# A change to a kernel

A Trainium2 kernel in raw Bass. Each change is traced through the code before it is run; then its result is given, and at the end why.

## The inputs

From the reference program:

~~~python
D_MODEL = 1024
BATCH = 1
SEQ = 1024
DEPTH = 1
DEC_BATCH = 8
DEC_SEQ = 16
PAST_LEN = 256
CHUNK = 64
RET_HEADS = 8
RET_DK = 64
RET_DV = 64
ATT_HEADS = 8
ATT_KV_HEADS = 2
ATT_HD = 64
IDX_HEADS = 8
IDX_DIM = 64
TOPK_MAX = 256
N_BUCKETS = 32
MAX_DISTANCE = 128
D_FF = 4 * D_MODEL
Q_BLOCK = 128
ROPE_BASE = 10000.0
EPS = 1e-6
RET_W = RET_HEADS * RET_DV
ATT_W = ATT_HEADS * ATT_HD
MIX_W = RET_W + ATT_W
SPLIT_SIZES = [RET_HEADS * RET_DK, RET_HEADS * RET_DK, RET_W, RET_W,
               ATT_W, ATT_KV_HEADS * ATT_HD, ATT_KV_HEADS * ATT_HD,
               IDX_HEADS * IDX_DIM, IDX_DIM, IDX_HEADS]
D_IN = sum(SPLIT_SIZES)
SPLIT_OFFSETS = [int(o) for o in np.cumsum(SPLIT_SIZES)[:-1]]
kernel_name = "hybrid_retention_dsa_stream_step"
_drawn_inputs = setup_inputs
def setup_inputs(seed: int = 0) -> dict:
    key = jax.random.key(seed)
    ks = jax.random.split(key, 16)
    nrm = lambda k, shape, s: jax.random.normal(k, shape, jnp.float32) * s
    return {
        "x_prompt": nrm(ks[0], (BATCH, SEQ, D_MODEL), 1.0),
        "x_sample": nrm(ks[1], (DEC_BATCH, DEC_SEQ, D_MODEL), 1.0),
        "state_ret": nrm(ks[2], (DEPTH, DEC_BATCH, RET_HEADS, RET_DK, RET_DV), 1.0),
        "cache_k": nrm(ks[3], (DEPTH, DEC_BATCH, PAST_LEN, ATT_KV_HEADS, ATT_HD), 1.0),
        "cache_v": nrm(ks[4], (DEPTH, DEC_BATCH, PAST_LEN, ATT_KV_HEADS, ATT_HD), 1.0),
        "cache_kidx": nrm(ks[5], (DEPTH, DEC_BATCH, PAST_LEN, IDX_DIM), 1.0),
        "w_in": nrm(ks[6], (DEPTH, D_MODEL, D_IN), D_MODEL ** -0.5),
        "w_out": nrm(ks[7], (DEPTH, MIX_W, D_MODEL), MIX_W ** -0.5),
        "w_up": nrm(ks[8], (DEPTH, D_MODEL, D_FF), D_MODEL ** -0.5),
        "w_down": nrm(ks[9], (DEPTH, D_FF, D_MODEL), D_FF ** -0.5),
        "g_pre_mix": 1.0 + nrm(ks[10], (DEPTH, D_MODEL), 0.05),
        "g_post_mix": 1.0 + nrm(ks[11], (DEPTH, D_MODEL), 0.05),
        "g_pre_ffn": 1.0 + nrm(ks[12], (DEPTH, D_MODEL), 0.05),
        "g_post_ffn": 1.0 + nrm(ks[13], (DEPTH, D_MODEL), 0.05),
        "rel_bias": nrm(ks[14], (N_BUCKETS, ATT_HEADS), 0.5),
    }
def setup_inputs(seed=0):
    import zlib
    import numpy as np
    out = dict(_drawn_inputs(seed))
    spreads = {}
    factors = {}
    for name, (base, spread) in spreads.items():
        noise = np.random.default_rng([zlib.crc32(name.encode()), seed]).standard_normal(out[name].shape)
        drawn = base * np.exp(spread * noise) if base else spread * noise
        out[name] = __import__('jax').numpy.asarray(drawn.astype(out[name].dtype))
    for name, factor in factors.items():
        out[name] = (out[name] * factor).astype(out[name].dtype)
    return out
~~~

## The kernel

This version passes the check below. Parts that the changes do not touch are left out, as marked.

~~~python
from collections import namedtuple
from contextlib import ExitStack
import concourse.bass as bass
from concourse import mybir
from concourse.alu_op_type import AluOpType as ALU
import numpy as np
ACT = mybir.ActivationFunctionType
AX = mybir.AxisListType
F32 = mybir.dt.float32
F32R = mybir.dt.float32r
I32 = mybir.dt.int32
F16 = mybir.dt.float16
# ... lines 13 to 15 left out
DC = D // P
SEQ, STREAMS, NEW, PAST = 1024, 8, 16, 256
PT = SEQ // P
TILES = PT + 1
TOK = TILES * P
HEADS, HD = 8, 64
# ... lines 22 to 25 left out
LS = PAST + NEW
# ... lines 27 to 40 left out
Q_ORDER = [PT] + list(range(PT))
# ... lines 42 to 44 left out
def constants():
# ... lines 46 to 50 left out
    pos = np.concatenate([np.arange(SEQ), PAST + np.tile(np.arange(NEW), STREAMS)]).astype(f)
# ... lines 52 to 79 left out
    c["own"] = (i[:, None] // NEW == np.arange(STREAMS)[None, :]).astype(f)
    sp = np.zeros((P, 240))
    sp[i, 112 + i % NEW] = 1
    c["spread"] = sp.astype(f)
    fo = np.zeros((P, STREAMS, P))
    for s in range(STREAMS):
        fo[:, s, :] = (i[:, None] // NEW == s) & (i[:, None] % NEW == i[None, :] % NEW)
    c["fold"] = fo.astype(f)
    rel = np.arange(TOEP) - LS
# ... lines 89 to 101 left out
    for n, t in enumerate(SELECTED):
        k, keys = (TOPK_S, LS) if t == PT else (TOPK, P * (t + 1))
# ... lines 104 to 109 left out
def hybrid_layer_kernel(nc, a, o):
# ... lines 111 to 127 left out
    with ExitStack() as top:
# ... lines 129 to 133 left out
        def alloc(ctx, name, shape, dt=F32):
            return ctx.enter_context(nc.sbuf_tensor(name, shape, dt))
# ... lines 136 to 140 left out
        scores = alloc(phase_a, "scores", [P, first_key(PT) + LS])
        score = [scores[:, first_key(t):first_key(t + 1)] for t in range(PT)] + [scores[:, first_key(PT):]]
        xs = scores[:, first_key(PT) - 4 * D:first_key(PT)].rearrange("p (b d) -> p b d", b=4)
        akT = alloc(phase_a, "akT", [P, P])
        spare, bias_s = alloc(phase_a, "spare", [P, 2048]), alloc(phase_a, "bias_s", [P, LS])
        ring_scope = phase_a.enter_context(ExitStack())
        aS = [alloc(ring_scope, f"aS_{n}", [P, DC, P], F32R) for n in ("hi", "lo")]
        ring = WeightRing(nc, ring_scope, sem, w_in, stage)
# ... lines 149 to 152 left out
        index_block(nc, a, x_p, x_s, rows, sem, ident, a_tile, ring, akT, xs, score, iw_d, toep_d,
# ... lines 154 to 158 left out
        with ExitStack() as banks:
# ... lines 160 to 163 left out
            with ExitStack() as ctx:
                retention = retention_programs(nc, ctx, wide, narrow, a, sem, ident, a_tile, ring, score, spare, mix,
                                               aq_d, st_p, st_s)
            ring_scope.close()
            with ExitStack() as ctx:
                attention, mT = attention_programs(
                    nc, ctx, wide, narrow, a, sem, ident, ring, aq_d, akT, score, toep_d, spare, bias_s, mix,
# ... lines 171 to 219 left out
def repeated(ap, axis, n):
    ap = ap.unsqueeze(axis)
    shape = list(ap.shape)
# ... lines 223 to 226 left out
class WeightRing:
    def __init__(self, nc, ctx, sem, w_in, stage):
# ... lines 229 to 251 left out
        self.hi = ctx.enter_context(nc.sbuf_tensor("w_hi", [P, RING, 512], F32R))
        self.lo = ctx.enter_context(nc.sbuf_tensor("w_lo", [P, RING, 512], F32R))
# ... lines 254 to 263 left out
        for dst, src in b["pieces"](self.raw[:, j % 2], pair):
            sp.dma_start(dst, src).then_inc(self.raw_in[j % 2], 16)
    def _views(self, c):
        b = self.blocks[c // DC]
        raw = self.raw[:, (c // 2) % 2, c % 2, 0:b["cols"]]
        hi, lo = self.hi[:, c % RING, 0:b["cols"]], self.lo[:, c % RING, 0:b["cols"]]
        if b.get("regroup"):
            raw = raw.rearrange("p (g m d) -> p g m d", g=KV, d=HD)
            hi = hi.rearrange("p (m g d) -> p g m d", g=KV, d=HD)
            lo = lo.rearrange("p (m g d) -> p g m d", g=KV, d=HD)
        return raw, hi, lo
    def split_hi(self, act, c):
        raw, hi, _ = self._views(c)
        act.wait_ge(self.raw_in[(c // 2) % 2], self.arrived[c // 2])
        if c >= RING:
            b, d = divmod(c - RING, DC)
            if d < DC - 1:
                act.wait_ge(self.used, (DC - 1) * b + d + 1)
            else:
                act.wait_ge(*self.blocks[b]["through"])
        self.nc.scalar.activation(hi, raw, ACT.Copy).then_inc(self.hi_done, 1)
    def split_lo(self, pool, c):
        raw, hi, lo = self._views(c)
        pool.wait_ge(self.hi_done, c + 1)
        self.nc.gpsimd.tensor_tensor(lo, raw, hi.bitcast(F32), ALU.subtract).then_inc(self.lo_done, 1)
def columns(w, c0, c1):
    return lambda pair: w[pair * 256:(pair + 1) * 256, c0:c1].rearrange("(k p) n -> p k n", k=2)
def three_products(nc, out, lhs, rhs, first, last):
    nc.tensor.matmul(out, lhs[0], rhs[0], start=first, stop=False)
    nc.tensor.matmul(out, lhs[0], rhs[1], start=False, stop=False)
    return nc.tensor.matmul(out, lhs[1], rhs[0], start=False, stop=last)
def split_points(first, units):
    plan = {u: [] for u in range(units)}
    for c in range(4):
        plan[first + c].append(c)
    plan[units - 1] += [4, 5, 6, 7]
# ... lines 300 to 317 stand in the diff
            eb = lambda n, s, dt=F32: early.enter_context(nc.sbuf_tensor(n, s, dt))
            xn, junk, gain = eb("n_xn", [P, 2, D]), eb("n_junk", [P, D]), eb("n_gain", [P, D])
            onehot, rbias = eb("onehot", [BUCKETS, TOEP]), eb("rbias", [BUCKETS, HEADS])
        qs = sb("qs", [P, 2, HEADS, 2, HD], F32R)
        iqT = sb("iqT", [P, 2, HEADS, P], F32R)
        iqS = sb("iqS", [P, STREAMS, HEADS * NEW], F32R)
        toep, st = sb("toep", [HEADS, TOEP]), sb("n_st", [P, 4, TILES])
        ikT = [sb(f"ikT_{n}", [P, TOK], F32R) for n in ("hi", "lo")]
        iw = sb("iw", [P, TILES, HEADS])
        zs = sb("zs", [P, 2, Z_COLS])
        rl = sb("rl", [P, 3, 512])
        spread = sb("spread", [P, 240])
        past = sb("ix_past", [P, 2, 2, P])
        kiT = [sb(f"kiT_{n}", [P, 2, LS], F32R) for n in ("hi", "lo")]
        rls = sb("rls", [P, 2, LS])
        wT = sb("wT", [P, STREAMS])
        pj = [ctx.enter_context(nc.psum_tensor(f"ix_pj{i}", [P, 512], F32)) for i in range(2)]
        tq = [ctx.enter_context(nc.psum_tensor(f"ix_tq{i}", [P, 512], F32)) for i in range(2)]
        ix = [ctx.enter_context(nc.psum_tensor(f"ix_ps{i}", [P, 512], F32)) for i in range(3)]
        sm = ctx.enter_context(nc.psum_tensor("ix_sum", [P, 512], F32))
        const_in = sem("ix_const_in")
        proj, evac = sem("ix_proj"), sem("ix_evac")
        z_sb, z_out = sem("ix_z_sb"), [sem("ix_z_out0"), sem("ix_z_out1")]
        z_turned, z_kept, z_kept_lo = sem("ix_z_turned"), sem("ix_z_kept"), sem("ix_z_kept_lo")
        q_hi, q_lo, q_turned, q_kept = (sem(f"ix_q_{n}") for n in ("hi", "lo", "turned", "kept"))
        iw_out, wT_in = sem("ix_iw_out"), sem("ix_wT_in")
        scored, relued, added = sem("ix_scored"), sem("ix_relued"), sem("ix_added")
        past_in = [sem("ix_past_in0"), sem("ix_past_in1")]
        p_turned, p_kept, p_kept_lo, p_new = (sem(f"ix_p_{n}") for n in ("turned", "kept", "kept_lo", "new"))
        s_scored, s_weighted, s_summed = sem("ix_s_scored"), sem("ix_s_weighted"), sem("ix_s_summed")
        s_copied = sem("ix_s_copied")
        bias_in, toep_mm, toep_sb, toep_out = (sem(f"n_{n}") for n in ("bias_in", "toep_mm", "toep_sb", "toep_out"))
        norm_in, x_in = sem("n_const_in"), [sem(f"n_x_in{i}") for i in range(4)]
# ... lines 351 to 356 stand in the diff
            def rows_in(t):
                if t >= 4:
                    sp.wait_ge(scaled, t - 3)
                sp.dma_start(x[:, t % 4], rows(x_p, x_s, t)).then_inc(x_in[t % 4], 16)
            rows_in(0)
            sp.dma_start(gain[:], broadcast_row(a["g_pre_mix"])).then_inc(norm_in, 16)
            sp.dma_start(ident[:], a["ident"]).then_inc(norm_in, 16)
            rows_in(1)
            sp.dma_start(onehot[:], a["onehot"]).then_inc(bias_in, 16)
            sp.dma_start(rbias[:], a["rel_bias"]).then_inc(bias_in, 16)
            ring.load(sp, 0)
            ring.load(sp, 1)
            rows_in(2)
            ring.load(sp, 2)
            rows_in(3)
            ring.load(sp, 3)
            for t in range(4, TILES):
                rows_in(t)
            sp.dma_start(spread[:], a["spread"]).then_inc(const_in, 16)
            for j in (4, 5):
                ring.load(sp, j)
            def past_keys_in(s):
                if s >= 2:
                    sp.wait_ge(p_turned, s - 1)
                src = a["cache_kidx"][0, s].rearrange("(k p) d -> p k d", p=P)
                for b in range(2):
                    sp.dma_start(past[:, s % 2, :, 64 * b:64 * b + 64], src).then_inc(past_in[s % 2], 16)
            for t in range(TILES):
                if t in (3, 5):
                    ring.load(sp, 6 + (t == 5))
                if t >= PT - 1:
                    past_keys_in(t - PT + 1)
                sp.wait_ge(z_sb, t + 1)
                for lo, hi, pd, sd in ((0, 128, ck_pf, ck_sf), (128, 256, cv_pf, cv_sf),
                                       (256, 320, ci_pf, ci_sf)):
                    sp.dma_start(rows(pd, sd, t), zs[:, t % 2, lo:hi]).then_inc(z_out[t % 2], 16)
# ... lines 393 to 395 left out
            with nc.allow_non_contiguous_dma(reason="4 KB once"):
                for h in range(HEADS):
                    sp.dma_start(wT[NEW * h:NEW * (h + 1), :],
                                 iw_d[:, h].rearrange("(s i) -> i s", i=NEW)).then_inc(wT_in, 16)
            for j in range(8, 12):
                ring.load(sp, j)
            for s in range(2, STREAMS):
# ... lines 403 to 407 left out
        def _(act):
# ... lines 409 to 427 left out
            def keep_z(t):
                for c in plan[t]:
                    ring.split_hi(act, DC + c)
                act.wait_ge(proj, t + 1)
                if t >= 2:
                    act.wait_ge(z_out[t % 2], 48 * (t // 2))
                    act.wait_ge(z_turned, t - 1)
                nc.scalar.activation(zs[:, t % 2], pj[t % 2][:, 0:Z_COLS], ACT.Copy).then_inc(z_sb, 1)
                nc.scalar.mul(iw[:, t, :], pj[t % 2][:, Z_COLS - HEADS:Z_COLS],
                              float(HEADS ** -0.5)).then_inc(evac, 1)
            square(0)
            square(1)
            act.wait_ge(toep_mm, 1)
            nc.scalar.activation(toep[:], tq[1][0:HEADS, 0:TOEP], ACT.Copy).then_inc(toep_sb, 1)
            act.wait_ge(toep_sb, 1)
            act.dma_start(toep_d[:, :, 0:TOEP], repeated(toep[:], 1, NEW)).then_inc(toep_out, 16)
            for t in range(TILES + 3):
                if 1 <= t < TILES - 1:
                    square(t + 1)
                if t < TILES:
                    rows_hi(t)
                if t == 1:
                    for c in range(DC):
                        ring.split_hi(act, c)
                if 2 <= t < TILES + 2:
                    keep_z(t - 2)
                if t >= 3:
                    keep_turned(t - 3)
            def high(n):
                act.wait_ge(proj, TILES + n + 1)
                if n >= 2:
                    act.wait_ge(q_turned, n - 1)
                nc.scalar.activation(qs[:, n % 2, :, 0], pj[(TILES + n) % 2][:].rearrange(
                    "p (h d) -> p h d", h=HEADS), ACT.Copy).then_inc(q_hi, 1)
            def keep(n):
                act.wait_ge(q_turned, n + 1)
                for k in range(2):
                    heads = slice(4 * k, 4 * k + 4)
                    if QT[n] == PT:
# ... lines 467 to 474 stand in the diff
                act.wait_ge(p_turned, s + 1)
# ... lines 476 to 487 stand in the diff
                        if j >= 3:
                            act.wait_ge(added, j - 2)
                        nc.scalar.activation(rl[:, j % 3, 0:w], ix[j % 3][:, 0:w], ACT.Relu,
                                             scale=float(HD ** -0.5)).then_inc(relued, 1)
                if n < NQ:
                    high(n)
                if 1 <= n <= 4:
# ... lines 495 to 502 stand in the diff
                pool.wait_ge(squared, t + 1)
                nc.gpsimd.tensor_scalar(st[:, 1, t:t + 1], st[:, 0, t:t + 1], 1.0 / D, EPS,
                                        ALU.mult, ALU.add).then_inc(mean, 1)
                pool.wait_ge(mean, t + 1)
                nc.gpsimd.tensor_tensor(st[:, 2, t:t + 1], st[:, 1, t:t + 1], st[:, 3, t:t + 1],
                                        ALU.pow).then_inc(root, 1)
            nc.gpsimd.memset(st[:, 3, :], -0.5).then_inc(half_set, 1)
            pool.wait_ge(half_set, 1)
            for t in range(3):
                inverse_root(t)
            for c in range(DC):
                ring.split_lo(pool, c)
            for t in range(3, TILES):
                inverse_root(t)
                if t >= 4 and t - 4 < 4:
                    ring.split_lo(pool, DC + t - 4)
            def new_keys(s):
                if s >= 2:
                    pool.wait_ge(s_scored, s - 1)
                for k in range(2):
                    nc.gpsimd.tensor_copy(kiT[k][:, s % 2, PAST:LS], ikT[k][:, SEQ + s * NEW:SEQ + (s + 1) * NEW]
                                          .bitcast(F32)).then_inc(p_new, 1)
            for c in range(DC + 4, 2 * DC):
                ring.split_lo(pool, c)
# ... lines 527 to 536 stand in the diff
                nc.vector.memset(score[t][:], 0.0).then_inc(s_copied, 1)
            dve.wait_ge(s_copied, 2)
            for t in range(2):
                nc.vector.memset(score[t][0:CHUNK, P * (t + 1) - CHUNK:P * (t + 1)], MASKED).then_inc(s_copied, 1)
            def scale(t):
                dve.wait_ge(root, t + 1)
                dve.wait_ge(x_in[t % 4], 16 * (t // 4 + 1))
                if t >= 2:
                    dve.wait_ge(turned, 2 * (t - 1))
                nc.vector.scalar_tensor_tensor(xn[:, t % 2], x[:, t % 4], st[:, 2, t:t + 1], gain[:],
                                               ALU.mult, ALU.mult).then_inc(scaled, 1)
            def rows_lo(t):
                for k in range(2):
                    dve.wait_ge(hi_done, 2 * t + k + 1)
                    chunks = slice(4 * k, 4 * k + 4)
                    nc.vector.tensor_tensor(a_tile(1, t)[:, chunks],
                                            xbank[2 * (t % 2) + k][:].rearrange("p (c n) -> p c n", c=4),
                                            a_tile(0, t)[:, chunks].bitcast(F32), ALU.subtract).then_inc(lo_done, 1)
            def keys_lo(t):
                dve.wait_ge(z_kept, t + 1)
                k = slice(t * P, (t + 1) * P)
                nc.vector.tensor_tensor(ikT[1][:, k], tq[t % 2][:, P:2 * P], ikT[0][:, k].bitcast(F32),
                                        ALU.subtract).then_inc(z_kept_lo, 1)
            dve.wait_ge(norm_in, 32)
            scale(0)
            for t in range(TILES + 3):
                if t + 1 < TILES:
                    scale(t + 1)
                if t < TILES:
                    rows_lo(t)
                if t >= 3:
                    keys_lo(t - 3)
            dve.wait_ge(evac, TILES)
            def low(n):
                dve.wait_ge(q_hi, n + 1)
                nc.vector.tensor_tensor(qs[:, n % 2, :, 1],
                                        pj[(TILES + n) % 2][:].rearrange("p (h d) -> p h d", h=HEADS),
                                        qs[:, n % 2, :, 0].bitcast(F32), ALU.subtract).then_inc(q_lo, 1)
            def past_low(s):
# ... lines 576 to 585 stand in the diff
                        acc, r = score[t][:, c0:c0 + w], rl[:, j % 3, 0:w]
                        if h == 0:
                            nc.vector.tensor_scalar(acc, r, iw[:, t, h:h + 1], None, ALU.mult).then_inc(added, 1)
                        else:
                            dve.wait_ge(added, j)
                            nc.vector.scalar_tensor_tensor(acc, r, iw[:, t, h:h + 1], acc,
                                                           ALU.mult, ALU.add).then_inc(added, 1)
                if group(n, DC - 1):
                    t = QT[n - 2]
                    dve.wait_ge(added, group(n, DC - 1)[-1] + 1)
                    nc.vector.memset(score[t][0:CHUNK, P * (t + 1) - CHUNK:P * (t + 1)],
# ... lines 597 to 617 stand in the diff
            def turn(t):
                pe.wait_ge(z_sb, t + 1)
                if t >= 2:
                    pe.wait_ge(z_kept_lo, t - 1)
                if t == 1:
                    pe.wait_ge(toep_sb, 1)
                nc.tensor.transpose(tq[t % 2][:, 0:P], zs[:, t % 2, 0:P], ident[:])
                nc.tensor.transpose(tq[t % 2][:, P:2 * P], zs[:, t % 2, 256:384], ident[:]).then_inc(z_turned, 1)
            def turn_rows(t):
                pe.wait_ge(scaled, t + 1)
                if t >= 2:
                    pe.wait_ge(lo_done, 2 * (t - 1))
                for c in range(DC):
                    mm = nc.tensor.transpose(xbank[2 * (t % 2) + c // 4][:, (c % 4) * P:(c % 4 + 1) * P],
                                             xn[:, t % 2, c * P:(c + 1) * P], ident[:])
                    if c % 4 == 3:
                        mm.then_inc(turned, 1)
            pe.wait_ge(bias_in, 32)
            nc.tensor.matmul(tq[1][0:HEADS, 0:TOEP], rbias[:], onehot[:],
                             start=True, stop=True).then_inc(toep_mm, 1)
            pe.wait_ge(norm_in, 32)
            turn_rows(0)
            for t in range(TILES):
                if t + 1 < TILES:
                    turn_rows(t + 1)
                if t >= 2:
                    pe.wait_ge(evac, t - 1)
                pe.wait_ge(lo_done, 2 * (t + 1))
                for c in range(DC):
                    if t == 0:
                        pe.wait_ge(ring.lo_done, c + 1)
                    mm = three_products(nc, pj[t % 2][:, 0:Z_COLS],
                                        [a_tile(n, t)[:, c] for n in range(2)],
                                        [ring.hi[:, c, 0:Z_COLS], ring.lo[:, c, 0:Z_COLS]],
                                        c == 0, c == DC - 1)
                    if t == TILES - 1 and c < DC - 1:
                        mm.then_inc(ring.used, 1)
                mm.then_inc(proj, 1)
                if t >= 1:
                    turn(t - 1)
            turn(TILES - 1)
            def turn_queries(n):
                pe.wait_ge(q_hi, n + 1)
                pe.wait_ge(q_lo, n + 1)
                if n == 0:
# ... lines 663 to 679 stand in the diff
                        pe.wait_ge(evac, TILES - 1 + n)
                    else:
                        pe.wait_ge(q_lo, n - 1)
                for c in range(DC):
                    if n < NQ:
                        if n == 0:
                            pe.wait_ge(ring.lo_done, DC + c + 1)
                        k = (DC + c) % RING
                        mm = three_products(nc, pj[(TILES + n) % 2][:], [a_tile(n, t)[:, c] for n in range(2)],
                                            [ring.hi[:, k, :], ring.lo[:, k, :]], c == 0, c == DC - 1)
                        if c == DC - 1:
# ... lines 691 to 731 stand in the diff
    FIRST = 2
    sb = lambda n, s, dt=F32: ctx.enter_context(nc.sbuf_tensor(n, s, dt))
    cos2, sin2 = sb("cos2", [P, TILES, HD]), sb("sin2", [P, TILES, HD])
    decay = sb("decay", [P, 2, HEADS, P])
    rowdec, carry, own = sb("rowdec", [P, 2, PAIRS, 4]), sb("carry", [P, 2, PAIRS]), sb("own", [P, STREAMS])
    ra, rb = sb("ra", [P, 256]), sb("rb", [P, 256])
    rot, rotd = sb("rot", [P, 2, 256]), sb("rotd", [P, 3, 256])
    qkT, sT = sb("qkT", [P, 2, 2, P]), sb("sT", [P, 2, 2, P])
    ou = sb("ou", [P, 2, 128])
    state = sb("state", [P, 2, 64])
    th, sg, sq = sb("th", [P, 2, 128]), sb("sg", [P, 4, 128]), sb("sq", [P, 128])
    og = sb("og", [P, 2, 128])
    st = sb("rt_st", [P, 3, 2, 2])
    half = sb("rt_half", [P, 2])
    s0 = sb("s0", [P, STREAMS, HD])
    qkvg = sb("qkvg", [P, 4, 512])
    qm = sb("qm", [P, STREAMS * (P + NEW)])
    s1 = sb("s1", [P, STREAMS, HD])
    vm = sb("vm", [P, 2, STREAMS, HD])
    ns = len(SELECTED)
    goal, c_sum, c_diff = sb("sl_goal", [P, 2, ns]), sb("sl_sum", [P, ns]), sb("sl_diff", [P, ns], I32)
    flip, drop = sb("sl_flip", [P, ns], I32), sb("sl_drop", [P, ns], I32)
    key, key_on = sb("sl_key", [P, ns], I32), sb("sl_key_on", [P, ns], I32)
    low_edge, high_edge = sb("sl_low", [P, ns]), sb("sl_high", [P, ns])
    rank, way = sb("sl_rank", [P, ns]), sb("sl_way", [P, ns])
    act_junk = spare[:, 0:512].bitcast(BF16)
    dve_junk = spare[:, 512:832].bitcast(BF16)
    ramp, above = spare[:, 1024:1536].bitcast(F16), spare[:, 1536:2048].bitcast(F16)
    tq, tu, pj = narrow[0], narrow[1], [narrow[3], narrow[2]]
    ts, to = (x[:].rearrange("p (b n) -> p b n", b=2) for x in wide)
    const_in, s0_in = sem("rt_const_in"), sem("rt_s0_in")
    proj, evac = sem("rt_proj"), sem("rt_evac")
    rot_a, rot_b, rot_c, rot_d = (sem(f"rt_rot_{n}") for n in "abcd")
    turned, kept = sem("rt_turned"), sem("rt_kept")
    s_done, s_dec = sem("rt_s_done"), sem("rt_s_dec")
    o_done, ou_done = sem("rt_o_done"), sem("rt_ou_done")
# ... lines 768 to 784 left out
    def sync_first(sp):
        sp.dma_start(goal[:], a["goal"]).then_inc(goal_in, 16)
        for dst, name in ((cos2, "cos2"), (sin2, "sin2"), (decay, "decay"), (rowdec, "rowdec"),
                          (carry, "carry"), (own, "own")):
            sp.dma_start(dst[:], a[name]).then_inc(const_in, 16)
# ... lines 790 to 797 left out
        for i in range(NR + 4):
            pr, t = unit(i)
            if t in LOADS and i < NR:
                ring.load(sp, 4 * (FIRST + pr + 1) + LOADS.index(t))
# ... lines 802 to 827 left out
    def scalar(act):
# ... lines 829 to 865 left out
        def count(i, n):
# ... lines 867 to 880 left out
            nc.scalar.activation(act_junk[:, 0:P * (t + 1)], score[t][:], ACT.Sign, scale=-1.0, bias=limit,
                                 accum_out=c_sum[:, n:n + 1]).then_inc(sl_act, 1)
        for i in range(NT + 1):
# ... lines 884 to 887 left out
            for c in splits[:2]:
                ring.split_hi(act, DC * (FIRST + pr + 1) + c)
# ... lines 890 to 893 left out
            for c in splits[2:]:
                ring.split_hi(act, DC * (FIRST + pr + 1) + c)
# ... lines 896 to 900 left out
    def gpsimd(pool):
# ... lines 902 to 904 left out
        pool.wait_ge(const_in, 96)
        plan = split_points(2, TILES)
        def rotate(r):
# ... lines 908 to 912 left out
            nc.gpsimd.tensor_tensor(ra[:].rearrange("p (b d) -> p b d", b=4),
                                    qkvg[:, r % 4, 0:256].rearrange("p (b d) -> p b d", b=4),
                                    repeated(cos2[:, t], 1, 4), ALU.mult).then_inc(rot_a, 1)
# ... lines 916 to 923 left out
            nc.gpsimd.tensor_tensor(
                rotd[:, r % 3].rearrange("p (b d) -> p b d", b=4),
                rot[:, r % 2].rearrange("p (b d) -> p b d", b=4),
                repeated(rowdec[:, kind, pr, :], 2, HD), ALU.mult).then_inc(rot_d, 1)
            if kind:
# ... lines 929 to 931 left out
                for b in range(2):
                    v = qkvg[:, r % 4, 256 + 64 * b:320 + 64 * b]
                    nc.gpsimd.tensor_tensor(vm[:, b], repeated(v, 1, STREAMS),
                                            repeated(own[:], 2, HD),
                                            ALU.mult).then_inc(vm_done, 1)
        def norm(r):
# ... lines 938 to 940 left out
            nc.gpsimd.tensor_scalar(st[:, 1, r % 2, :], st[:, 0, r % 2, :], 4.0 / HD, 4.0 * EPS,
                                    ALU.mult, ALU.add).then_inc(ms_done, 1)
# ... lines 943 to 947 left out
        for i in range(NR + 3):
            if 1 <= i <= NR:
                rotate(i - 1)
            if i < NR:
                pr, t = unit(i)
                for c in plan[t]:
                    ring.split_lo(pool, DC * (FIRST + pr + 1) + c)
            if i >= 3:
                norm(i - 3)
    def vector(dve):
# ... lines 958 to 962 left out
        dve.wait_ge(const_in, 96)
        def count(i, n):
# ... lines 965 to 974 left out
            cells = score[SELECTED[n]][:]
# ... lines 976 to 1028 left out
        def classify(n):
            nonlocal classed
            cells = score[SELECTED[n]][:]
# ... lines 1032 to 1035 left out
            nc.vector.scalar_tensor_tensor(part, cells, low_edge[:, n:n + 1], ramp[:, 0:cells.shape[1]],
                                           ALU.is_ge, ALU.mult).then_inc(sl_above, 1)
# ... lines 1038 to 1044 left out
        def settle_rank(i):
# ... lines 1046 to 1048 left out
            nc.vector.scalar_tensor_tensor(way[:], way[:], 0.5, goal[:, 1, :], ALU.subtract,
                                           ALU.mult).then_inc(sl_way, 1)
            dve.wait_ge(sl_way, 2 * i + 2)
            nc.vector.scalar_tensor_tensor(rank[:], way[:], 2.0 ** -i, rank[:], ALU.mult,
                                           ALU.add).then_inc(sl_rank, 1)
        def mask_out(n):
            cells = score[SELECTED[n]][:]
            nc.vector.tensor_scalar(cells, cells, rank[:, n:n + 1], MASKED, ALU.is_lt,
                                    ALU.mult).then_inc(sl_mask, 1)
        def rotate(r):
# ... lines 1059 to 1064 left out
            nc.vector.tensor_tensor(rbv[:, :, 0:32], x[:, :, 32:64],
                                    repeated(sin2[:, t, 0:32], 1, 4), ALU.mult)
            nc.vector.tensor_tensor(rbv[:, :, 32:64], x[:, :, 0:32],
                                    repeated(sin2[:, t, 32:64], 1, 4),
                                    ALU.mult).then_inc(rot_b, 1)
        def open_gate(r):
# ... lines 1071 to 1073 left out
            nc.vector.scalar_tensor_tensor(sg[:, r % 4], th[:, r % 2], 1.0, qkvg[:, r % 4, 384:512],
                                           ALU.add, ALU.mult).then_inc(sg_done, 1)
        def weigh(r):
# ... lines 1077 to 1088 left out
            nc.vector.tensor_tensor(sT[:, r % 2], ts[:, :, 0:P],
                                    decay[:, int(t == PT), 2 * pr:2 * pr + 2, :],
                                    ALU.mult).then_inc(s_dec, 1)
        def advance(r):
            pr, t = unit(r)
            dve.wait_ge(o_done, r + 1)
            if t < PT:
# ... lines 1096 to 1100 left out
                else:
                    dve.wait_ge(carried, n)
                    nc.vector.scalar_tensor_tensor(state[:, t % 2], state[:, (t - 1) % 2],
                                                   carry[:, 0, pr:pr + 1], tu[:, 0:HD],
                                                   ALU.mult, ALU.add).then_inc(carried, 1)
            else:
# ... lines 1107 to 1109 left out
                nc.vector.scalar_tensor_tensor(s1[:].rearrange("p s e -> p (s e)"),
                                               s0[:].rearrange("p s e -> p (s e)"),
                                               carry[:, 1, pr:pr + 1], tu[:],
                                               ALU.mult, ALU.add).then_inc(s1_done, 1)
        def finish(r):
# ... lines 1115 to 1119 left out
            for b in range(2):
                c = slice(64 * b, 64 * b + 64)
                nc.vector.scalar_tensor_tensor(og[:, r % 2, c], ou[:, r % 2, c], st[:, 2, r % 2, b:b + 1],
                                               sg[:, r % 4, c], ALU.mult, ALU.mult).then_inc(og_done, 1)
# ... lines 1124 to 1151 left out
    def tensor(pe):
# ... lines 1153 to 1167 left out
        def outputs(r):
# ... lines 1169 to 1182 left out
            for b in range(2):
# ... lines 1184 to 1187 left out
                if sample:
                    for s in range(STREAMS):
                        nc.tensor.matmul(out, qm[h, s * P:(s + 1) * P], s0[h, s],
                                         start=False, stop=(s == STREAMS - 1))
# ... lines 1192 to 1204 left out
        for i in range(NT):
# ... lines 1206 to 1208 left out
            for c in range(DC):
                g = DC * (FIRST + pr) + c
                if i % TILES == 0:
                    pe.wait_ge(ring.lo_done, g + 1)
                mm = three_products(nc, pj[i % 2][:], [a_tile(n, t)[:, c] for n in range(2)],
                                    [ring.hi[:, g % RING, :], ring.lo[:, g % RING, :]],
                                    c == 0, c == DC - 1)
                if i < NR and t == TILES - 1 and c < DC - 1:
                    mm.then_inc(ring.used, 1)
# ... lines 1218 to 1229 left out
def attention_programs(nc, ctx, wide, narrow, a, sem, ident, ring, aq_d, akT, mask, toep_d, spare, bias_s, mix, ck_pf, cv_pf, cv_s,
                    w_out, w_mix, w_raw):
    NU = PT * HEADS
    NS = STREAMS
# ... lines 1234 to 1243 left out
    aqS = sb("aqS", [P, STREAMS, 4, NEW])
# ... lines 1245 to 1254 left out
    ps = sb("ps", [P, 2, LS])
    kpT = sb("kpT", [P, 2, LS])
    oa = spare[:, 0:D].rearrange("p (b n) -> p b n", b=2)
    with ExitStack() as streams_only:
        fold = streams_only.enter_context(nc.sbuf_tensor("fold", [P, STREAMS, P], F32))
        vnew = streams_only.enter_context(nc.sbuf_tensor("vnew", [NEW, STREAMS, P], F32))
# ... lines 1261 to 1303 left out
    def turned_views(n, p, part, bank):
        i = pieces_of(n).index(p)
# ... lines 1306 to 1331 left out
    def sync_first(sp):
        sp.wait_ge(ring.lo_done, ring.chunks)
# ... lines 1334 to 1336 left out
        for q0 in range(0, P, NEW):
            sp.dma_start(bias[q0:q0 + NEW],
                         skew(LS - P - q0, [[TOEP, NEW], [head_size, HEADS], [1, 2 * P]])
                         ).then_inc(toep_in, 16)
        sp.dma_start(vt[:], cv_pf.rearrange("(t p) n -> p t n", p=P)).then_inc(v_in, 16)
        for h in range(HEADS):
            sp.dma_start(bias_s[h * NEW:(h + 1) * NEW, :],
                         skew(h * head_size + LS - PAST, [[TOEP, NEW], [1, LS]])).then_inc(toep_s_in, 16)
# ... lines 1345 to 1380 left out
    def scalar(act):
# ... lines 1382 to 1392 left out
        def keep_keys(s):
# ... lines 1394 to 1400 left out
            nc.scalar.activation(kpT[:, s % 2, PAST:LS], akT[:, s * NEW:(s + 1) * NEW],
# ... lines 1402 to 1447 left out
    def vector(dve):
        def logits_s(s):
# ... lines 1450 to 1454 left out
            nc.vector.tensor_tensor_reduce(ps[:, s % 2], bank_of("logits", s)[:, 0:LS], bias_s[:], 0.125, HIGHEST,
# ... lines 1456 to 1459 left out
        def out_s(s):
# ... lines 1461 to 1464 left out
            nc.vector.tensor_scalar(os_[:, s % 2], bank_of("out", s)[:, 0:HD], rdens[:, s:s + 1], None,
                                    ALU.mult).then_inc(s_o, 1)
# ... lines 1467 to 1495 left out
        def out(t):
# ... lines 1497 to 1500 left out
            nc.vector.tensor_tensor(oa[:, t % 2].rearrange("p (h d) -> p h d", h=HEADS),
                                    po[:].rearrange("p (h d) -> p h d", h=HEADS),
                                    repeated(rden[:], 2, HD), ALU.mult).then_inc(oa_done, 1)
        def lower_queries(n):
            for p in pieces_of(n):
# ... lines 1506 to 1510 left out
                if pieces_of(n).index(p) < 2:
# ... lines 1512 to 1544 left out
    def tensor(pe):
# ... lines 1546 to 1576 left out
        def qk_s(s):
# ... lines 1578 to 1582 left out
            for g in range(KV):
                r = slice(64 * g, 64 * g + 64)
                nc.tensor.matmul(out[r, 0:LS], aqS[r, s].rearrange("p m i -> p (m i)"),
                                 kpT[r, s % 2, :], start=True, stop=False)
            nc.tensor.matmul(out[:, 0:LS], fold[:, s], mask[PT][:], start=False, stop=True).then_inc(s_qk, 1)
# ... lines 1588 to 1670 left out
def output_programs(nc, ctx, wide, narrow, a, x_p, x_s, rows, w, w_up, w_down, sem, ident, mix, hres, nT, raw_u, mx, mT, half):
# ... lines 1672 to 1766 left out
    def gpsimd(pool):
# ... lines 1768 to 1774 left out
        for t in range(TILES):
            for j in range(2):
                n = 2 * t + j
                pool.wait_ge(sq_done, n + 1)
                nc.gpsimd.tensor_scalar(st[:, 3 * j + 1, t:t + 1], st[:, 3 * j, t:t + 1], 1.0 / D, EPS,
                                        ALU.mult, ALU.add).then_inc(ms_done, 1)
# ... lines 1781 to 1789 left out
    def vector(dve):
# ... lines 1791 to 1797 left out
        for t in range(TILES):
# ... lines 1799 to 1804 left out
            nc.vector.scalar_tensor_tensor(h[:, t % 2], yb[t % 2][:], st[:, 2, t:t + 1], g1[:],
                                           ALU.mult, ALU.mult).then_inc(t_done, 1)
# ... lines 1807 to 1809 left out
            nc.vector.scalar_tensor_tensor(x[:, t % 2], h[:, t % 2], st[:, 5, t:t + 1], g2[:],
                                           ALU.mult, ALU.mult).then_inc(hn_done, 1)
# ... lines 1812 to 1836 left out
def mlp_programs(nc, ctx, wide, paired, narrow, a, rows, w_up, w_down, sem, ident, nT, raw_u, stage, half, under, wu0,
                 last_tile, hres, y_p, y_s):
    STEPS = DFF // FB
# ... lines 1840 to 1852 left out
    up_done, relued, f_sq, f_hi, f_lo = (sem(f"ml_{n}") for n in ("up", "relu", "f_sq", "f_hi", "f_lo"))
# ... lines 1854 to 1897 left out
    def scalar(act):
# ... lines 1899 to 1907 left out
        def square(gi, b, wait_used):
# ... lines 1909 to 1911 left out
            nc.scalar.activation(rf[:, b], up[b][:, :, 0:GT], ACT.Relu).then_inc(relued, 1)
            act.wait_ge(relued, gi + 1)
# ... lines 1914 to 1951 left out
    def gpsimd(pool):
# ... lines 1953 to 1963 left out
        def rescale(t):
            pool.wait_ge(sq_done, t + 1)
            nc.gpsimd.tensor_scalar(st[:, 1, t:t + 1], st[:, 0, t:t + 1], 1.0 / D, EPS,
                                    ALU.mult, ALU.add).then_inc(ms_done, 1)
# ... lines 1968 to 1987 left out
    def vector(dve):
# ... lines 1989 to 2023 left out
        def normalize(t):
# ... lines 2025 to 2027 left out
            nc.vector.scalar_tensor_tensor(acc[:, t], acc[:, t], st[:, 2, t:t + 1], gain,
                                           ALU.mult, ALU.mult).then_inc(n_done, 1)
# ... lines 2030 to 2058 left out
    def tensor(pe):
        def ups(i, q, first):
# ... lines 2061 to 2064 left out
            if not (first and q < 2):
                pe.wait_ge(relued, i * G2 + q - 1)
# ... lines 2067 to 2103 left out
        last = STEPS // 2
        downs(last * G2 - 1, last * T2 - 3, STEPS - 1, G2 - 1, False)
# ... lines 2106 to 2108 left out
_OUTS = [(1, SEQ, D), (STREAMS, NEW, D), (1, 1, HEADS, HD, HD), (1, 1, SEQ, KV, HD), (1, 1, SEQ, KV, HD),
         (1, 1, SEQ, HD), (1, STREAMS, HEADS, HD, HD), (1, STREAMS, NEW, KV, HD), (1, STREAMS, NEW, KV, HD),
         (1, STREAMS, NEW, HD)]
# ... lines 2112 to 2125 left out
~~~

## The check

Each version is built for the chip and then run in the instruction-level simulator with its race detector on. The run must end, and the outputs must be finite and agree with the reference within bounds. A version can fail by a data race, a semaphore race, a deadlock, NaN or inf, wrong values, a read of memory that it has not written, or a refusal by the build. The simulator fills memory that was never written with NaN and refuses most reads of bytes that still belong to an earlier tile.

## Change 1, to the kernel above

~~~diff
--- before.py
+++ after.py
@@ -300,18 +300,28 @@
     return plan
 def index_block(nc, a, x_p, x_s, rows, sem, ident, a_tile, ring, akT, x, score, iw_d, toep_d, caches):
     ck_pf, cv_pf, ci_pf, ck_sf, cv_sf, ci_sf = caches
-    QT = list(range(2, PT)) + [PT]
+    QT = [7, 6, 5, PT, 4, 3, 2]
     NQ = len(QT)
+    STREAMS_AT = QT.index(PT) + 2
     units_of = lambda t: [(t, h, c0, min(512, P * (t + 1) - c0)) for h in range(HEADS)
                           for c0 in range(0, P * (t + 1), 512)]
-    units = [x for t in range(2, PT) for x in units_of(t)]
+    units = [x for t in QT if t != PT for x in units_of(t)]
     NU = len(units)
     def group(n, c):
-        if not 2 <= n < NQ + 1:
+        if not 2 <= n < NQ + 2 or QT[n - 2] == PT:
             return range(0)
         t = QT[n - 2]
         first, size = units.index((t, 0, 0, min(512, P * (t + 1)))), len(units_of(t)) // DC
         return range(first + c * size, first + (c + 1) * size)
+    before_streams = sum(len(units_of(t)) for t in QT[:QT.index(PT)])
+    step_of = lambda n, c: DC * (n - STREAMS_AT) + c
+    turn_at = {(s if s >= 2 else s - 4): s for s in range(STREAMS)}
+    keep_at = {(s if s >= 2 else s - 3): s for s in range(STREAMS)}
+    low_at = {(s if s >= 2 else s - 2): s for s in range(STREAMS)}
+    score_at = {(s if s < 2 else s + 2): s for s in range(STREAMS)}
+    weigh_at = {(s + 1 if s < 2 else s + 2): s for s in range(STREAMS)}
+    sum_at = {s + 3: s for s in range(STREAMS)}
+    copy_at = STREAMS + 3
     with ExitStack() as ctx:
         sb = lambda n, s, dt=F32: ctx.enter_context(nc.sbuf_tensor(n, s, dt))
         with ExitStack() as early:
@@ -351,6 +361,7 @@
         squared, mean, root, scaled = sem("n_squared"), sem("n_mean"), sem("n_root"), sem("n_scaled")
         turned, hi_done, lo_done, half_set = sem("n_turned"), sem("n_hi"), sem("n_lo"), sem("n_half")
         xbank = [ix[0], ix[1], ix[2], sm]
+        sx = [ix[(before_streams + 1 + k) % 3] for k in range(2)]
         blk = ctx.enter_context(nc.Block())
         @blk.sync
         def _(sp):
@@ -467,8 +478,9 @@
                         out = iqS[:].rearrange("p s (h i) -> p h s i", i=NEW)[:, heads]
                         src = tq[k][:].rearrange("p (h s i) -> p h s i", h=4, i=NEW)
                     else:
-                        if n >= 2:
-                            act.wait_ge(scored, group(n, DC - 1)[-1] + 1)
+                        last = [m for m in range(2, n + 1) if m % 2 == n % 2 and group(m, 0)]
+                        if last:
+                            act.wait_ge(scored, group(last[-1], DC - 1)[-1] + 1)
                         out, src = iqT[:, n % 2, heads], tq[k][:].rearrange("p (h i) -> p h i", h=4)
                     nc.scalar.activation(out, src, ACT.Copy).then_inc(q_kept, 1)
             def keep_past(s):
@@ -476,12 +488,12 @@
                 if s >= 2:
                     act.wait_ge(s_scored, s - 1)
                 nc.scalar.activation(kiT[0][:, s % 2, 0:PAST], tq[s % 2][:, 0:PAST], ACT.Copy).then_inc(p_kept, 1)
-            for n in range(NQ + 1):
+            for n in range(NQ + 2):
                 for c in range(DC):
-                    if c == 2 and n >= 1:
+                    if c == 2 and 1 <= n <= NQ:
                         keep(n - 1)
-                    if n == NQ and c in (5, 6):
-                        keep_past(c - 5)
+                    if step_of(n, c) in keep_at:
+                        keep_past(keep_at[step_of(n, c)])
                     for j in group(n, c):
                         w = units[j][3]
                         act.wait_ge(scored, j + 1)
@@ -495,8 +507,6 @@
                     ring.split_hi(act, 2 * DC + n - 1)
             for c in range(4, DC):
                 ring.split_hi(act, 2 * DC + c)
-            for s in range(2, STREAMS):
-                keep_past(s)
         @blk.gpsimd
         def _(pool):
             def inverse_root(t):
@@ -527,10 +537,12 @@
             pool.wait_ge(z_kept_lo, TILES)
             for s in range(2):
                 new_keys(s)
-            for c in range(2 * DC, 3 * DC):
+            for c in range(2 * DC, 2 * DC + 4):
                 ring.split_lo(pool, c)
             for s in range(2, STREAMS):
                 new_keys(s)
+            for c in range(2 * DC + 4, 3 * DC):
+                ring.split_lo(pool, c)
         @blk.vector
         def _(dve):
             for t in range(2):
@@ -576,10 +588,24 @@
                 dve.wait_ge(p_kept, s + 1)
                 nc.vector.tensor_tensor(kiT[1][:, s % 2, 0:PAST], tq[s % 2][:, 0:PAST],
                                         kiT[0][:, s % 2, 0:PAST].bitcast(F32), ALU.subtract).then_inc(p_kept_lo, 1)
-            for n in range(NQ + 1):
+            def weigh_s(s):
+                if s == 0:
+                    dve.wait_ge(wT_in, 16 * HEADS)
+                dve.wait_ge(s_scored, s + 1)
+                if s >= 2:
+                    dve.wait_ge(s_summed, s - 1)
+                nc.vector.tensor_scalar(rls[:, s % 2, :], sx[s % 2][:, 0:LS], 0.0, wT[:, s:s + 1],
+                                        ALU.max, ALU.mult).then_inc(s_weighted, 1)
+            for n in range(NQ + 2):
                 for c in range(DC):
-                    if n == NQ and c >= DC - 2:
-                        past_low(c - DC + 2)
+                    k = step_of(n, c)
+                    if k in low_at:
+                        past_low(low_at[k])
+                    if k in weigh_at:
+                        weigh_s(weigh_at[k])
+                    if k == copy_at:
+                        dve.wait_ge(s_summed, STREAMS)
+                        nc.vector.tensor_copy(score[PT][:], sm[:, 0:LS]).then_inc(s_copied, 1)
                     for j in group(n, c):
                         t, h, c0, w = units[j]
                         dve.wait_ge(relued, j + 1)
@@ -597,21 +623,6 @@
                                      OUTSIDE).then_inc(s_copied, 1)
                 if n < NQ:
                     low(n)
-            def weigh_s(s):
-                dve.wait_ge(s_scored, s + 1)
-                if s >= 2:
-                    dve.wait_ge(s_summed, s - 1)
-                nc.vector.tensor_scalar(rls[:, s % 2, :], ix[s % 2][:, 0:LS], 0.0, wT[:, s:s + 1],
-                                        ALU.max, ALU.mult).then_inc(s_weighted, 1)
-            dve.wait_ge(wT_in, 16 * HEADS)
-            for s in range(STREAMS):
-                if s >= 2:
-                    past_low(s)
-                if s >= 1:
-                    weigh_s(s - 1)
-            weigh_s(STREAMS - 1)
-            dve.wait_ge(s_summed, STREAMS)
-            nc.vector.tensor_copy(score[PT][:], sm[:, 0:LS]).then_inc(s_copied, 1)
             dve.wait_ge(s_copied, 3 + PT)
         @blk.tensor
         def _(pe):
@@ -663,17 +674,37 @@
                     pe.wait_ge(z_kept_lo, TILES)
                 else:
                     pe.wait_ge(q_kept, 2 * n)
+                if n + 1 >= STREAMS_AT:
+                    pe.wait_ge(p_kept_lo, 2 if n + 1 == STREAMS_AT else STREAMS)
                 for h in range(HEADS):
                     mm = nc.tensor.transpose(tq[h // 4][:, h % 4 * P:(h % 4 + 1) * P],
                                              qs[:, n % 2, h].rearrange("p k d -> p (k d)").bitcast(F32), ident[:])
                 mm.then_inc(q_turned, 1)
             def past_turn(s):
                 pe.wait_ge(past_in[s % 2], 32 * (s // 2 + 1))
+                pe.wait_ge(q_kept, 2 * (STREAMS_AT - 1 if s < 2 else STREAMS_AT))
                 if s >= 2:
                     pe.wait_ge(p_kept_lo, s - 1)
                 nc.tensor.transpose(tq[s % 2][:, 0:P], past[:, s % 2, 0, :], ident[:])
                 nc.tensor.transpose(tq[s % 2][:, P:2 * P], past[:, s % 2, 1, :], ident[:]).then_inc(p_turned, 1)
-            for n in range(NQ + 1):
+            def past_score(s):
+                pe.wait_ge(p_kept_lo, s + 1)
+                pe.wait_ge(p_new, 2 * (s + 1))
+                pe.wait_ge(q_kept, 2 * (STREAMS_AT - 1))
+                if s >= 2:
+                    pe.wait_ge(s_weighted, s - 1)
+                else:
+                    pe.wait_ge(relued, before_streams)
+                for k in range(2):
+                    mm = nc.tensor.matmul(sx[s % 2][:, 0:LS], iqS[:, s], kiT[k][:, s % 2, :],
+                                          start=(k == 0), stop=(k == 1))
+                mm.then_inc(s_scored, 1)
+            def past_sum(s):
+                pe.wait_ge(const_in, 16)
+                pe.wait_ge(s_weighted, s + 1)
+                nc.tensor.matmul(sm[:, 0:LS], spread[:, 112 - NEW * s:240 - NEW * s], rls[:, s % 2, :],
+                                 start=(s == 0), stop=(s == STREAMS - 1)).then_inc(s_summed, 1)
+            for n in range(NQ + 2):
                 if n < NQ:
                     t = QT[n]
                     if n < 2:
@@ -691,41 +722,28 @@
                             mm.then_inc(proj, 1)
                         elif n == NQ - 1:
                             mm.then_inc(ring.used, 1)
-                    if c == 2 and n >= 1:
+                    if c == 2 and 1 <= n <= NQ:
                         turn_queries(n - 1)
-                    if n == NQ and c in (4, 5):
-                        pe.wait_ge(q_kept, 2 * NQ)
-                        past_turn(c - 4)
+                    k = step_of(n, c)
+                    if k in turn_at:
+                        past_turn(turn_at[k])
+                    if k in score_at:
+                        past_score(score_at[k])
+                    if k in sum_at:
+                        past_sum(sum_at[k])
                     for j in group(n, c):
                         tj, h, c0, w = units[j]
                         if j >= 3:
                             pe.wait_ge(relued, j - 2)
+                        if before_streams < j < before_streams + 3:
+                            pe.wait_ge(s_weighted, STREAMS - 2 + j - before_streams)
                         pe.wait_ge(q_kept, 2 * (n - 1))
                         q = iqT[:, n % 2, h]
                         nc.tensor.matmul(ix[j % 3][:, 0:w], q, ikT[0][:, c0:c0 + w], start=True, stop=False)
                         nc.tensor.matmul(ix[j % 3][:, 0:w], q, ikT[1][:, c0:c0 + w],
                                          start=False, stop=True).then_inc(scored, 1)
             pe.wait_ge(relued, NU)
-            pe.wait_ge(q_kept, 2 * NQ)
-            def past_sum(s):
-                pe.wait_ge(s_weighted, s + 1)
-                nc.tensor.matmul(sm[:, 0:LS], spread[:, 112 - NEW * s:240 - NEW * s], rls[:, s % 2, :],
-                                 start=(s == 0), stop=(s == STREAMS - 1)).then_inc(s_summed, 1)
-            pe.wait_ge(const_in, 16)
-            for s in range(STREAMS):
-                if 2 <= s + 1 < STREAMS:
-                    past_turn(s + 1)
-                pe.wait_ge(p_kept_lo, s + 1)
-                pe.wait_ge(p_new, 2 * (s + 1))
-                if s >= 2:
-                    pe.wait_ge(s_weighted, s - 1)
-                for k in range(2):
-                    mm = nc.tensor.matmul(ix[s % 2][:, 0:LS], iqS[:, s], kiT[k][:, s % 2, :],
-                                          start=(k == 0), stop=(k == 1))
-                mm.then_inc(s_scored, 1)
-                if s >= 1:
-                    past_sum(s - 1)
-            past_sum(STREAMS - 1)
+            pe.wait_ge(s_summed, STREAMS)
 def retention_programs(nc, ctx, wide, narrow, a, sem, ident, a_tile, ring, score, spare, mix, aq_d, st_p, st_s):
     NR = PAIRS * TILES
     NT = NR + TILES
~~~

### Trace

1. The diff, hunk by hunk.
 - Head: QT becomes `[7, 6, 5, PT, 4, 3, 2]`, NQ stays 7, STREAMS_AT is 5, `group` skips PT, and step tables are added.
 - `sx` names two of the three `ix` banks.
 - ACT: the `iqT` guard changes, the loop runs to NQ + 2, and `keep_past` moves to steps.
 - Pool: `new_keys(2..7)` moves ahead of `split_lo` 20..23.
 - DVE: `past_low`, `weigh_s` and the copy into `score[PT]` move into the loop.
 - PE: turns, scores and sums move into the loop with new waits, and the tail is removed.

2. Tables. `step_of(n, c)` = 8(n-5)+c, so n=4 covers -8..-1, n=5 covers 0..7 and n=6 covers 8..15.
 - turn: -4, -3, 2..7. keep: -3, -2, 2..7. low: -2, -1, 2..7.
 - score: 0, 1, 4..9. weigh: 1, 2, 4..9. sum: 3..10. copy: 11.
 - No table has colliding keys, and each stream appears once in each. All steps fall inside n=4..6 of a loop over 0..8.

3. Units. Tiles 7, 6, 5 and 4 have 16 units each, and tiles 3 and 2 have 8 each, so NU = 80 and `before_streams` = 48. `group` gives 2 units per c for n=2, 3, 4, 6 and 1 for n=7, 8; n=5 is empty. `group(8)` reads QT[6]=2, and its wait `q_kept >= 2*(n-1)` = 14 is exactly seven keeps. Every unit is issued.

4. Does `sx` collide with score units? `sx` = ix[49%3], ix[50%3] = ix[1], ix[2]. Streams 0 and 1 wait `relued >= 48`, so ACT has read every earlier bank. Later streams wait `s_weighted >= s-1`, the DVE read of the same bank by s-2. Unit 48 uses ix[0], untouched by streams. Unit 49 (ix[1]) waits `s_weighted` 7, which is stream 6; unit 50 (ix[2]) waits 8, which is stream 7. Unit 51 uses ix[0] with `relued` 49, and unit 52 uses ix[1] with `relued` 50, past unit 49. These waits also keep two engines out of one bank, which the Trainium skill's PSUM page makes a hardware error.

5. Can those waits hang? PE step 8 issues score(6), sum(5), then units 48 and 49. DVE step 8 does weigh(6) before the additions of 48, so unit 49 is released. PE step 9 issues score(7), sum(6), then unit 50; DVE reaches weigh(7) after additions 48 and 49, whose relus need only those units. No cycle.

6. The `tq` banks. PE at n=4, c=2 turns queries 3. past_turn(0) at c=4 waits `q_kept >= 8`, four keeps, so both banks have been read. turn_queries(4) at step 2 waits `p_kept_lo >= 2`, so past_low(0) and (1) have read them. past_turn(2) follows it and waits `q_kept >= 10`, set by keep(4), which ACT does at c==2 before `keep_past(2)`. turn_queries(5) at step 10 waits `p_kept_lo` 8, and low(7) stands at step 7. Each reuse is ordered after ACT and DVE reads, since `past_low` waits `p_kept`.

7. Middle trip, step 4. PE: turn(4) waits `p_kept_lo` 3 (DVE step 2); score(2) waits `p_kept_lo` 3, `p_new` 6, `s_weighted` 1; sum(1) waits `s_weighted` 2. ACT keep_past(4) waits `p_turned` 5 and `s_scored` 3, both from this PE step. DVE low(4) waits `p_kept` 5, then weigh(2) waits `s_scored` 3 and `s_summed` 1 (PE step 3). Step 5 repeats it: score(3) needs `s_weighted` 2, and sum(2) needs 3 from DVE step 4. The chain moves forward only. At step 2, low(2) precedes weigh(1); its keep needs turn(2) and score(0), neither needing weigh(1). Last trip: PE sum(7) at step 10 needs weigh(7) at step 9, and DVE waits `s_summed` 8 at step 11.

8. Pool. Is `p_new` 6 reachable? `new_keys(2)` stands behind `split_lo` 16..19, which need `hi_done` up to 20. ACT splits 16..19 after n=1..4, before step 0. Chunks 20..23 are split on ACT after the loop; had they stayed before `new_keys(2)`, PE would have waited on them, but the diff puts them after. Their ring reuse wait is in terms of `used`, still incremented at n == NQ-1 = 6.

9. SP loads 8..11 before `past_keys_in(2)`. The wait inside `load` is left out. If it waits for the raw buffer's earlier readers, load 11 needs chunks 18 and 19 split, which happens at n=4 on ACT and then on Pool behind only `new_keys(0..1)`. That does not depend on step 2. Streams 0 and 1 are loaded in SP's tile loop at t=7, 8. Lines 403 to 407 are unseen.

10. `kiT` and `rls`. keep_past(s) and new_keys(s) wait `s_scored >= s-1`, the last read of the slot by stream s-2. The DVE read of `kiT[0]` is covered too, because scoring waited `p_kept_lo`. weigh_s(s) waits `s_summed >= s-1` before overwriting `rls[s % 2]`. `wT_in` is awaited at s=0, and `const_in` inside `past_sum` covers `spread`.

11. `iqT` guard. keep(5) writes slot 1; group(5) is empty, so the list is [3] and the wait is for group(3), the true last reader since query 3 went to `iqS`. keep(6) takes list [2, 4, 6] and waits group(6), issued by PE in n=6 before keep(6) in n=7. keep(2) and keep(4) wait groups 2 and 4. `iqS` is written once, by keep(3), and `past_score` waits `q_kept` 8.

12. Query pipeline. PE n=6 waits `q_lo` 5, done by DVE at the end of n=4. turn_queries(5) at n=6 needs high(5) and low(5), issued after n=5 on ACT and DVE; DVE gets there through low(7) and weigh(5) at step 7. Those need keep_past(7) with `s_scored` 6, and score(5) is PE step 7. It closes. DVE's step 8 then has no need of turn_queries(5).

13. `sm` and results. `sm` was `xbank[3]`, whose readers finished before `lo_done` 18, awaited for the last projection. It opens with `start=(s == 0)`; score units interleave in other banks. The PSUM page limits a start flag's clearing to its own bank, so the sum is kept. `s_copied` totals 2+2+6+1 = 11 = 3+PT. The copy targets columns from 4608 up, outside the `xs` region. Operand shapes, dtypes and allocation sizes are unchanged.

14. Removed tail. Its `q_kept`, `const_in` and `s_weighted` waits reappear within the moved functions, and DVE still waits the copy. `k` on PE is reassigned only after its ring use.

15. Weighing: no fault emerges. The riskiest new access is unit 49's matmul into ix[1] just after stream 6, closed by `pe.wait_ge(s_weighted, STREAMS - 2 + j - before_streams)`. The residual risk is SP's unseen load waits. The forecast is a pass.

Verdict before the run: it passes the check (chance of passing: 90 in 100).

### Result

The version passed the check. It also gave the right result on a Trainium2 chip.

## Why change 1 passed

A near version deadlocked:

~~~text
DeadlockException: Deadlock detected!
simulate(): machine quiescent with 10 timeline(s) still parked — deadlock:
  Core 0: PE waits for DVE, DVE waits for ACT, ACT waits for PE.
  The program has branches, so an instruction said to be still to come may never run.
  Core 0: PE is stuck at I-2057 (EventSemaphore, just before kernel.py:742): ix_s_weighted (Sem131) is 7 and must be >= 8. DVE I-1078 (TensorScalarPtr, kernel.py:597) would add 1, but comes 2 instructions after I-1075, where DVE is stuck.
[cut]
~~~

From that version to this one:

~~~diff
--- before.py
+++ after.py
@@ -737,5 +737,5 @@
                             pe.wait_ge(relued, j - 2)
                         if before_streams < j < before_streams + 3:
-                            pe.wait_ge(s_weighted, STREAMS)
+                            pe.wait_ge(s_weighted, STREAMS - 2 + j - before_streams)
                         pe.wait_ge(q_kept, 2 * (n - 1))
                         q = iqT[:, n % 2, h]
~~~

The easiest place to break was the reuse of the two stream banks by the first score units after the streams. `before_streams` is 48, so `sx` is `ix[1]` and `ix[2]`. Unit 49 takes `ix[1]`, last used by stream 6, and unit 50 takes `ix[2]`, last used by stream 7. The line `pe.wait_ge(s_weighted, STREAMS - 2 + j - before_streams)` asks for 7 and 8, exactly the DVE reads of those banks.

The near version asked for `STREAMS`, 8, for both. Unit 49 is issued at step 8, after `past_score(6)` but before `past_score(7)` of step 9. The eighth increment comes from `weigh_s(7)`, which waits `s_scored` 8, and that stands behind unit 49 on PE. The message shows this: PE has `ix_s_weighted` at 7 and must have 8, and I-1078, which would add 1, lies after the I-1075 where DVE is stuck. Likely I-1075 is the addition of unit 49, waiting for an ACT relu that itself waits for unit 49's matmul.

The rule comes from the code and the message: an in-order queue must not wait for a count whose last increment depends on its own later instruction. That both banks need some wait is the PSUM page's bank rule; a version with no wait was not run.

The trace in hindsight. The forecast was right. Steps 4 and 5 decided it: they matched units 49 and 50 to streams 6 and 7 and walked PE steps 8 and 9 against DVE, the very cycle of the near version. Step 9 is false in "then on Pool behind only `new_keys(0..1)`": `split_lo` of chunks 12 to 15 and `pool.wait_ge(z_kept_lo, TILES)` also stand ahead. Neither depends on step 2, so its conclusion stays. Step 9 also rested on the unprinted waits in `load`, and step 8's ring reuse claim on the unprinted value of `RING`. The pass settles that neither blocks this version.

To carry over. When work that borrows banks of a rotation is interleaved into that rotation's loop, match each returning unit to the last borrower of its own bank, and check that the count it waits for is reached without any instruction issued later on the same queue.
